# A change to a kernel

A Trainium2 kernel in Tile for eight cores. Each change is traced through the code before it is run; then its result is given, and at the end why.

## The inputs

From the reference program:

~~~python
D_MODEL = 1024
BATCH = 1
SEQ = 512
DEPTH = 2
GRID_W = 64
CTX_LEN = 256
N_MIXERS = 2
N_A_LAYERS = (DEPTH + N_MIXERS - 1) // N_MIXERS
N_B_LAYERS = DEPTH // N_MIXERS
DN_ALPHA = (2.0 * DEPTH) ** 0.25
DN_BETA = (8.0 * DEPTH) ** -0.25
LN_EPS = 1e-5
CHUNK = 128
ROWS_PER_CHUNK = CHUNK // GRID_W
A_WIDTH = D_MODEL
A_HEADS = 8
A_GROUP = A_WIDTH // A_HEADS
GLA_HEADS = 4
GLA_DK = D_MODEL // 2 // GLA_HEADS
GLA_DV = D_MODEL // GLA_HEADS
GLA_QK = GLA_HEADS * GLA_DK
GLA_V = GLA_HEADS * GLA_DV
GLA_GATE_RANK = 16
GLA_TAU = 16.0
GLA_CHUNK = 64
GLA_IN = 2 * GLA_QK + 2 * GLA_V + 2 * GLA_GATE_RANK
PEER_HEADS = 8
PEER_NKEYS = 128
PEER_EXPERTS = PEER_NKEYS * PEER_NKEYS
PEER_QDIM = 128
PEER_HALF = PEER_QDIM // 2
PEER_TOPK = 16
PEER_BLOCK = 128
kernel_name = "hybrid_chunkmlp_gla_peer_prefix_dit"
_drawn_inputs = setup_float32
def setup_float32(seed: int = 0) -> dict:
    key = jax.random.key(0)
    ks = jax.random.split(key, 24)
    f32 = jnp.float32
    def nrm(k, shape, s):
        return jax.random.normal(k, shape, f32) * s
    d = D_MODEL
    return {
        "x": nrm(ks[0], (BATCH, SEQ, d), 1.0),
        "c": nrm(ks[1], (BATCH, d), 1.0),
        "ctx": nrm(ks[2], (BATCH, CTX_LEN, d), 1.0),
        "c_ctx": nrm(ks[3], (d,), 1.0),
        "w_mod": nrm(ks[4], (DEPTH, d, 6 * d), 0.5 * d ** -0.5),
        "b_mod": nrm(ks[5], (DEPTH, 6 * d), 0.01),
        "ln_g": 1.0 + nrm(ks[6], (DEPTH, 2, d), 0.01),
        "ln_b": nrm(ks[7], (DEPTH, 2, d), 0.01),
        "a_w_in": nrm(ks[8], (N_A_LAYERS, d, 2 * A_WIDTH), d ** -0.5),
        "a_norm_g": 1.0 + nrm(ks[9], (N_A_LAYERS, A_WIDTH), 0.01),
        "a_norm_b": nrm(ks[10], (N_A_LAYERS, A_WIDTH), 0.01),
        "a_w_s": nrm(ks[11], (N_A_LAYERS, A_HEADS, CHUNK, CHUNK), CHUNK ** -0.5),
        "a_b_s": 1.0 + nrm(ks[12], (N_A_LAYERS, A_HEADS, CHUNK), 0.01),
        "a_w_out": nrm(ks[13], (N_A_LAYERS, A_WIDTH, d), DN_BETA * A_WIDTH ** -0.5),
        "b_w_in": nrm(ks[14], (N_B_LAYERS, d, GLA_IN), d ** -0.5),
        "b_w_gate": nrm(ks[15], (N_B_LAYERS, 2, GLA_GATE_RANK, GLA_QK), GLA_GATE_RANK ** -0.5),
        "b_gate_bias": nrm(ks[16], (N_B_LAYERS, 2, GLA_QK), 0.01),
        "b_gn_g": 1.0 + nrm(ks[17], (N_B_LAYERS, GLA_V), 0.01),
        "b_w_out": nrm(ks[18], (N_B_LAYERS, GLA_V, d), DN_BETA * GLA_V ** -0.5),
        "p_w_q": nrm(ks[19], (DEPTH, d, PEER_HEADS * PEER_QDIM), d ** -0.5),
        "p_keys": nrm(ks[20], (DEPTH, 2, PEER_NKEYS, PEER_HALF), PEER_HALF ** -0.5),
        "p_u": nrm(ks[21], (DEPTH, PEER_EXPERTS, d), d ** -0.5),
        "p_v": nrm(ks[22], (DEPTH, PEER_EXPERTS, d), DN_BETA),
    }
def setup_float32(seed=0):
    import zlib
    import numpy as np
    out = dict(_drawn_inputs(seed))
    spreads = {}
    factors = {'ctx': 6.189,
     'c_ctx': 8.0,
     'b_mod': 4.544,
     'a_norm_g': 37.309,
     'a_norm_b': 40.541,
     'a_b_s': 42.475,
     'b_w_gate': 3.952,
     'b_gate_bias': 8.0,
     'b_gn_g': 64.0}
    for name, (base, spread) in spreads.items():
        noise = np.random.default_rng([zlib.crc32(name.encode()), seed]).standard_normal(out[name].shape)
        drawn = base * np.exp(spread * noise) if base else spread * noise
        out[name] = __import__('jax').numpy.asarray(drawn.astype(out[name].dtype))
    for name, factor in factors.items():
        out[name] = (out[name] * factor).astype(out[name].dtype)
    return out
def setup_inputs():
    return {k: jnp.asarray(v).astype(jnp.bfloat16) for k, v in setup_float32(0).items()}
~~~

## The kernel

This version passes the check below. Parts that the changes do not touch are left out, as marked.

~~~python
import math
from concourse import mybir, bass
AF = mybir.ActivationFunctionType
OP = mybir.AluOpType
BF = mybir.dt.bfloat16
F32 = mybir.dt.float32
I32 = mybir.dt.int32
U16 = mybir.dt.uint16
GROUPS = [list(range(8))]
ALPHA = 4.0 ** 0.25
EPS = 1e-5
ALL8 = ("core_a", "core_b", "hbm")
# ... lines 13 to 25 left out
class K:
    def __init__(self, tc, ins, outs):
        self.tc, self.nc, self.ins, self.out = tc, tc.nc, ins, outs[0]
    def xchg(self, out, in_, stream=None, **kw):
        with self.tc.collective(replica_groups=GROUPS, shared_outs=[out], sems=1, stream=stream) as cc:
# ... lines 31 to 33 left out
    def xreduce(self, out, in_, pattern, stream=None):
        with self.tc.collective(replica_groups=GROUPS, shared_outs=[out], shared_ins=[in_], sems=1, stream=stream) as cc:
            (recv,) = cc.sems
            inc = cc.remote_dma_broadcast_einops(out, in_, remote_sem=recv, reduce=pattern, op=OP.add)
            cc.wait_inc(recv, inc, acquire=[out], acquire_for_writing=[in_])
    def bk(self):
# ... lines 40 to 45 stand in the diff
        nc, cp = self.nc, self.cp
        ii = tp.tile([128, 128], I32, name="ii")
        nc.gpsimd.iota(ii[:], [[1, 128]], base=0, channel_multiplier=0)
        pi = cp.tile([128, 1], I32, name="pi")
# ... lines 50 to 52 left out
        pf = cp.tile([128, 1], F32, name="pf")
        nc.vector.tensor_copy(pf[:], pi[:])
        self.idf = cp.tile([128, 128], F32, name="idf")
        nc.vector.tensor_scalar(self.idf[:], iof[:], pf[:], None, OP.is_equal)
        self.idb = cp.tile([128, 128], BF, name="idb")
        nc.vector.tensor_copy(self.idb[:], self.idf[:])
        yield
        self.ik = cp.tile([128, 2, 128], I32, name="ik")
        nc.vector.tensor_copy(self.ik[:], ii[:].unsqueeze(1).to_broadcast([128, 2, 128]))
# ... lines 62 to 65 left out
        self.gmask = cp.tile([128, 2, 128], F32, name="gmask")
        nc.vector.tensor_scalar(self.gmask[:, 0, :], iof[:], pf[:], None, OP.is_ge)
        nc.vector.tensor_scalar(self.gmask[:, 1, :], iof[:], pf[:], None, OP.is_le)
        nc.vector.tensor_mul(self.gmask[:], self.gmask[:], same[:].unsqueeze(1).to_broadcast([128, 2, 128]))
        self.csel = cp.tile([128, 2], F32, name="csel")
        nc.vector.tensor_copy(self.csel[:, 1:2], jc[:])
        nc.vector.tensor_scalar(self.csel[:, 0:1], jc[:], -1.0, 1.0, OP.mult, OP.add)
        self.gmex = cp.tile([128, 2, 128], F32, name="gmex")
        nc.vector.tensor_tensor(self.gmex[:], same[:].unsqueeze(1).to_broadcast([128, 2, 128]), self.gmask[:], OP.subtract)
        self.io8 = cp.tile([128, 128, 8], BF, name="io8")
        nc.vector.tensor_copy(self.io8[:], ii[:].unsqueeze(2).to_broadcast([128, 128, 8]))
        self.ones = cp.tile([128, 128], BF, name="ones")
        nc.vector.memset(self.ones[:], 1.0)
        self.inv256 = cp.tile([128, 128], BF, name="inv256")
# ... lines 80 to 88 stand in the diff
        nc, cp, ins = self.nc, self.cp, self.ins
        rows = cp.tile([28, 128], BF, name="crows")
        nc.sync.dma_start(out=rows[0:8, :], in_=ins["c"][:, :].rearrange("o (k p) -> (o k) p", p=128))
        nc.sync.dma_start(out=rows[8:16, :], in_=ins["c_ctx"][:].rearrange("(k p) -> k p", p=128))
        nc.sync.dma_start(out=rows[16:28, :], in_=ins["b_mod"][:, :].rearrange("l (i p) -> (l i) p", p=128))
        return rows
    def vectors(self, rows):
        nc, cp, ins = self.nc, self.cp, self.ins
        ps = self.sm(BF)
        nc.tensor.transpose(ps[:, 0:28], rows[:], self.idb[0:28, 0:28])
        self.bm = cp.tile([128, 12], F32, name="bm")
        nc.vector.tensor_copy(self.bm[:], ps[:, 16:28])
        sc = cp.tile([128, 8, 2], F32, name="sc")
        nc.scalar.activation(sc[:].rearrange("p k g -> p g k"), ps[:, 0:16].rearrange("p (g k) -> p g k", g=2), AF.Silu)
        self.sc4 = cp.tile([128, 8, 4], BF, name="sc4")
        nc.vector.tensor_copy(self.sc4[:, :, 0:2], sc[:])
        nc.vector.tensor_sub(self.sc4[:, :, 2:4], sc[:], self.sc4[:, :, 0:2])
    def vectors2_load(self):
        nc, cp, ins = self.nc, self.cp, self.ins
        rows = cp.tile([67, 128], BF, name="vrows")
# ... lines 109 to 114 left out
    def vectors2(self, rows):
        nc, cp = self.nc, self.cp
        ps = self.sm(BF)
# ... lines 118 to 122 left out
    def mod_load(self, l, gate=None):
# ... lines 124 to 129 left out
    def mod_layer(self, l, wm):
        nc = self.nc
        pm = self.modp.tile([128, 6, 4], F32, name=f"pm{l}")
        for kh in range(2):
# ... lines 134 to 137 left out
            pv = ps[:, 0:24].rearrange("p (i g) -> p i g", g=4)
# ... lines 139 to 149 left out
    def mod_row(self, col, spans, t):
        nc = self.nc
        cb = self.rowp.tile([128, 8, 128], F32, name="cb", tag="cb", bufs=2)
        for g, a, b in spans:
            nc.vector.tensor_copy(cb[:, :, a:b], col[:, :, g:g + 1].to_broadcast([128, 8, b - a]))
        T = spans[-1][2]
        def go():
            for j in range(2):
                ps = self.sm()
                for k in range(4):
                    nc.tensor.matmul(ps[0:T, k * 128:(k + 1) * 128], lhsT=cb[:, j * 4 + k, 0:T], rhs=self.idf[:], start=True, stop=True)
                nc.scalar.copy(t[:, j * 512:(j + 1) * 512], ps[0:T, :])
        return t, go
    def gb(self, l, j, sh, s, name):
        nc = self.nc
        G = self.cp.tile([128, 8, 2], F32, name=name + "G")
        B = self.cp.tile([128, 8, 2], F32, name=name + "B")
        g = self.lng(l, j).unsqueeze(2).to_broadcast([128, 8, 2])
        b = self.lnb(l, j).unsqueeze(2).to_broadcast([128, 8, 2])
        nc.vector.scalar_tensor_tensor(G[:], s, 1.0, g, OP.add, OP.mult)
# ... lines 170 to 189 stand in the diff
    def fill(self, n=16):
# ... lines 191 to 196 stand in the diff
        nc.sync.dma_start(out=kn[:], in_=self.ins["p_keys"][l].rearrange("h k d -> k h d"))
        return kn
    def load_keys(self, l):
        nc = self.nc
        kn = self.kn[l]
        ps = self.sm(BF)
        nc.tensor.transpose(ps[:, 0:128], kn[:].rearrange("p a b -> p (a b)"), self.idb[:])
        if l == 1:
            kb = self.cp.tile([128, 128], BF, name="kb1")
            nc.vector.tensor_copy(kb[:], ps[:, 0:128])
            return kb
        kb = self.cp.tile([128, 256], BF, name=f"kb{l}")
# ... lines 209 to 212 left out
    def rstd(self, out, var, tp, nm):
        v = self.nc.vector
        shp = list(out.shape)
        a = tp.tile(shp, F32, name=nm + "a")
        t = tp.tile(shp, F32, name=nm + "t")
        z = tp.tile(shp, F32, name=nm + "z")
        v.tensor_scalar(a[:], var, EPS, 256.0, OP.add, OP.mult)
        v.tensor_scalar(z[:].bitcast(I32), a[:].bitcast(I32), 1, None, OP.logical_shift_right)
        v.tensor_scalar(z[:].bitcast(I32), z[:].bitcast(I32), -1.0, float(0x5f3759df), OP.mult, OP.add)
        for c, o in ((3.0, z[:]), (12.0, out)):
            if shp[1] == 1:
                v.scalar_tensor_tensor(t[:], z[:], a[:], z[:], OP.mult, OP.mult)
            else:
# ... lines 226 to 232 stand in the diff
            st = self.st[r0:r1]
        else:
            st = self.lnp.tile([96, 2, 6], F32, name="st" + sfx)[r0:r1]
            for j in range(2):
                nc.vector.bn_stats(st[:, j, :], y[r0:r1, j * 512:(j + 1) * 512])
# ... lines 238 to 252 stand in the diff
    def load_lr(self, l, j, T):
        nc = self.nc
        lr = self.lnp.tile([96, 2, 1024], BF, name="lr")
        nc.sync.dma_start(out=lr[0:T, 0, :], in_=self.ins["ln_g"][l, j:j + 1, :].partition_broadcast(T))
        nc.sync.dma_start(out=lr[0:T, 1, :], in_=self.ins["ln_b"][l, j:j + 1, :].partition_broadcast(T))
# ... lines 258 to 263 left out
    def to_hT(self, n, r0, r1, G, B, hi, lo, h32):
        nc = self.nc
        T = r1 - r0
# ... lines 267 to 286 left out
    def chunk_mlp(self, pool, rows, con):
        nc, ins = self.nc, self.ins
# ... lines 289 to 304 left out
        psr = self.sm()
        nc.tensor.matmul(psr[:, 0:128], lhsT=self.ones[:], rhs=wsT[:], start=True, stop=True)
        cst = pool.tile([128, 128], F32, name="cst")
        nc.vector.tensor_scalar(cst[:], psr[:, 0:128], self.vc[:, 65:66], None, OP.mult)
        mr = self.mr0 = self.mod_layer(0, self.wm0)
        mo = self.mo[0:1, 0, 0:1]
        self.after(xn[0:1, 4, 0:1], mo)
        nc.sync.dma_start(out=xn[:, 4:6], in_=ins["ctx"][0].rearrange("(t p) d -> p t d", p=128))
        self.after(wiu[0:1, 0, 0:1], mo)
        nc.sync.dma_start(out=wiu[:], in_=wi_src(0))
        bsb = pool.tile([128, 128], BF, name="bsb")
        self.after(bsb[0:1, 0:1], mo)
        nc.sync.dma_start(out=bsb[:], in_=ins["a_b_s"][0, 0:1, :].partition_broadcast(128))
        xo = self.modp.tile([96, 1024], BF, name="xo")
# ... lines 319 to 327 stand in the diff
            for k in range(8):
                nc.tensor.transpose(ps[:, k * 128:(k + 1) * 128], xn[:, t, k * 128:(k + 1) * 128], self.idb[:])
            eng = nc.scalar.copy if t % 2 else nc.vector.tensor_copy
# ... lines 331 to 335 left out
        nc.vector.tensor_scalar(s1[:], s, 1.0, None, OP.add)
        wsp = self.tabp.tile([128, 4, 8, 256], BF, name="wq", tag="wq", bufs=1)
        whi = [wsp[:, 0], wsp[:, 1]]
        wlo = [wsp[:, 2], wsp[:, 3]]
        w_in = {0: wiu, 128: wiv}
        bcs = lambda g: s1[:, :, g:g + 1].to_broadcast([128, 8, 128])
        def w32(c0, g, act):
            w = pool.tile([128, 8, 128], F32, name="w32", tag="w32", bufs=2)
            if act:
                for k in range(8):
                    nc.scalar.mul(w[:, k, :], w_in[c0][:, k, :], s1[:, k, g:g + 1])
# ... lines 347 to 358 stand in the diff
        hi(128, 1)
        vg = pool.tile([128, 6, 128], F32, name="vg")
        stt = pool.tile([128, 6, 6], F32, name="stt")
        pv = {}
        def vmm(t, w):
            g = 0 if t < 4 else 1
            if w is whi:
                pv[t] = self.bk() if t < 4 else self.sm()
            for k in range(8):
                nc.tensor.matmul(pv[t][:, 0:128], lhsT=xT[:, k, t * 128:(t + 1) * 128], rhs=w[g][:, k, 128:256], start=w is whi and k == 0, stop=False)
        for t in range(4):
            vmm(t, whi)
        psv = self.sm()
# ... lines 372 to 379 stand in the diff
        for t in range(6):
            if t == 4:
                for c in range(4, 6):
# ... lines 383 to 399 stand in the diff
        hi(0, 1)
        bu = pool.tile([128, 4], F32, name="bu")
        nc.vector.tensor_copy(bu[:], psc[:, 0:4])
        bus = pool.tile([128, 2], F32, name="bus")
        nc.vector.tensor_add(bus[:], bu[:, 0:2], bu[:, 2:4])
        lo(0, 1, w32(0, 1, True), nc.vector)
        self.g1[0], go = self.mod_row(mr[:, 2], ((0, 0, 64), (1, 64, 96)), self.modp.tile([96, 1024], F32, name="g1_0"))
        nc.vector.tensor_add(cst[:], cst[:], bsb[:])
        ug = pool.tile([128, 768], F32, name="ug")
        for g, (a, b) in enumerate(((0, 512), (512, 768))):
            ps = self.sm()
            for k in range(8):
                nc.tensor.matmul(ps[:, 0:b - a], lhsT=whi[g][:, k, 0:128], rhs=xT[:, k, a:b], start=k == 0, stop=False)
            for k in range(8):
                nc.tensor.matmul(ps[:, 0:b - a], lhsT=wlo[g][:, k, 0:128], rhs=xT[:, k, a:b], start=False, stop=k == 7)
            nc.scalar.activation(ug[:, a:b], ps[:, 0:b - a], AF.Gelu_apprx_tanh, bias=bus[:, g:g + 1])
        go()
        mv = pool.tile([128, 6, 2], F32, name="mv6")
        for t in range(6):
            nc.vector.bn_aggr(mv[:, t, :], str_[:, :, t * 6:(t + 1) * 6])
        rs = pool.tile([128, 6], F32, name="rs6")
# ... lines 421 to 424 left out
        for t2 in range(0, 8, 2):
# ... lines 426 to 430 left out
            if t2 > 0:
                tp = slice(t2 - 2, t2)
                nc.vector.tensor_sub(vlo[:, tp], vn[:, tp], vhi[:, tp])
        us = pool.tile([128, 768], F32, name="us", tag="w32", bufs=2)
        for a, b in ((0, 4), (4, 6)):
# ... lines 436 to 441 left out
            uv = us[:, a * 128:b * 128]
            nc.vector.scalar_tensor_tensor(uv.rearrange("p (t c) -> p t c", c=128), ps[:, 0:n * 128].rearrange("p (t c) -> p t c", c=128),
                                           self.vc[:, 64:65], cst[:].unsqueeze(1).to_broadcast([128, n, 128]), OP.mult, OP.add)
            nc.vector.tensor_mul(uv, uv, ug[:, a * 128:b * 128])
        uss = pool.tile([128, 8, 2, 96], BF, name="uss")
        for o, w, a in ((0, 64, 0), (64, 32, 512)):
# ... lines 448 to 454 stand in the diff
        self.g2[0] = [r[0] for r in rows]
        self.kb = [self.load_keys(0), self.load_keys(1)]
# ... lines 457 to 470 stand in the diff
        y = self.lnp.tile([96, 1024], F32, name="y")
        self.st = self.lnp.tile([96, 2, 6], F32, name="st")
        for j in range(2):
            cs = slice(j * 512, j * 512 + 512)
            nc.vector.tensor_mul(y[0:T, cs], pss[j][0:T, :], g1[:, cs])
            nc.vector.scalar_tensor_tensor(y[0:T, cs], x[0:T, cs], ALPHA, y[0:T, cs], OP.mult, OP.add)
            nc.vector.bn_stats(self.st[0:T, j, :], y[0:T, cs])
# ... lines 478 to 481 left out
    def rows1(self):
        mr = self.mr1
        self.g1[1], go1 = self.mod_row(mr[:, 2], ((0, 0, 64),), self.cp.tile([64, 1024], BF, name="g1_1"))
        t, go2 = self.mod_row(mr[:, 5], ((0, 0, 128),), self.cp.tile([128, 1024], BF, name="g2_1"))
        self.g2[1] = [t]
        return go1, go2
    def load_v(self, l, gate):
        V = self.tabp.tile([128, 16, 1024], BF, name="V", tag="V", bufs=1)
        for q in range(4):
            self.after(V[0:1, q * 4, 0:1], gate)
            self.nc.sync.dma_start(out=V[:, q * 4:(q + 1) * 4, :], in_=self.ins["p_v"][l, q * 512:(q + 1) * 512, :].rearrange("(e p) d -> p e d", p=128))
        return V
    def peer(self, l, n, lr, T, pool, wp):
        nc, ins = self.nc, self.ins
        hl = pool.tile([128, 2, 8, T], BF, name="hhl", tag="P", bufs=2)
        h32 = pool.tile([128, 8, T], F32, name="h32", tag="P", bufs=2)
        hi, lo = hl[:, 0], hl[:, 1]
        self.to_hT(n, 0, T, *self.GB2[l], hi, lo, h32[:])
        he = self.cp.tile([128, 8, 8 * T], BF, name="he", tag="he", bufs=1)
# ... lines 501 to 507 stand in the diff
        qhl = pool.tile([128, 2, 2, 4 * T], BF, name="qhl", tag="Wr", bufs=2)
        qhi, qlo = qhl[:, 0], qhl[:, 1]
        for b in range(2):
            for h in range(b * 4, b * 4 + 4):
                o = psq[b][:, (h % 4) * T:(h % 4) * T + T]
                for k in range(8):
                    w = self.wq[:, k, h * 128:(h + 1) * 128]
                    nc.tensor.matmul(o, lhsT=w, rhs=hi[:, k, :], start=k == 0, stop=False)
# ... lines 516 to 518 left out
        UT = self.UT
        G = pool.tile([128, 16, 8, T], BF, name="G")
        left = list(range(16))
        def mm1(n):
            for et in left[:n]:
                self.fill(1)
                ps = [self.bk() for _ in range(2 if T == 96 else 1)]
                for k in range(8):
                    w = UT[:, et, k, :]
                    if T == 96:
                        for hf in range(2):
                            nc.tensor.matmul(ps[hf][:, 0:384], lhsT=w, rhs=he[:, 4 * hf:4 * hf + 4, k * T:(k + 1) * T],
                                             start=k == 0, stop=k == 7)
                    else:
                        nc.tensor.matmul(ps[0][:], lhsT=w, rhs=he[:, :, k * T:(k + 1) * T], start=k == 0, stop=k == 7)
                if T == 96:
                    for hf in range(2):
                        nc.scalar.activation(G[:, et, hf * 4:hf * 4 + 4].rearrange("p r t -> p (r t)"), ps[hf][:, 0:384], AF.Gelu_apprx_tanh)
                else:
                    nc.scalar.activation(G[:, et].rearrange("p r t -> p (r t)"), ps[0][:], AF.Gelu_apprx_tanh)
            del left[:n]
        if l == 0:
            Q, H = T, 8
# ... lines 542 to 555 left out
        else:
            Q, H = 128, 4
# ... lines 558 to 582 left out
        cs = wp.tile([Q, H, 50], F32, name="cs")
# ... lines 584 to 610 left out
        nc.vector.tensor_reduce(Z[:], e16[:], mybir.AxisListType.X, OP.add)
        nc.vector.reciprocal(Z[:], Z[:])
        wb = wp.tile([Q, H, 50], BF, name="wb")
        nc.vector.tensor_tensor(wb[:], ec[:], Z[:].unsqueeze(2).to_broadcast([Q, H, 50]), OP.mult)
        wbi = wp.tile([Q, H, 50], I32, name="wbi")
# ... lines 616 to 621 left out
        p16i = p16[:].bitcast(I32).rearrange("p h k -> p (h k)")
        un = wp.tile([Q, 3, H * 16], I32, name="msk", tag="msk")
        nc.vector.tensor_scalar(un[:, 0], p16i, 22, 127, OP.logical_shift_right, OP.bitwise_and)
        nc.vector.tensor_scalar(un[:, 1], p16i, 15, 127, OP.logical_shift_right, OP.bitwise_and)
        nc.vector.tensor_scalar(un[:, 2], p16i, 0x7FFF, None, OP.bitwise_and)
# ... lines 627 to 633 stand in the diff
                nc.tensor.transpose(pst[:, i * 128:i * 128 + T], ub[:, i, :], self.idb[0:T, 0:T])
            else:
                for hh in range(2):
                    pr = slice(hh * 64, hh * 64 + 64)
                    nc.tensor.transpose(pst[pr, i * 128:i * 128 + T], ub[pr, i, :], self.idb[pr, pr])
# ... lines 639 to 642 left out
        wr4 = self.tabp.tile([128, 4, 8, 256], BF, name="wq", tag="wq", bufs=1)
        Wr = {g: wr4[:, g] for g in range(4)}
        for g in order:
            if g >= 4:
                w = pool.tile([128, 8, 256], BF, name="Wr", tag="Wr", bufs=2)
                Wr[g] = w[:]
            Ws = wp.tile([128, 8, 16, 16], BF, name="Ws", tag="Ws", bufs=2)
            for t8 in range(2):
                t0 = g * 16 + t8 * 8
                A = wp.tile([128, 128, 8], BF, name="A", tag="A", bufs=2)
                B = wp.tile([128, 128, 8], BF, name="B", tag="B", bufs=2)
                bc = lambda i: tl[:, i, t0:t0 + 8].unsqueeze(1).to_broadcast([128, 128, 8])
                nc.vector.tensor_tensor(B[:], self.io8[:], bc(1), OP.is_equal)
                nc.vector.tensor_tensor(A[:], self.io8[:], bc(0), OP.is_equal)
                nc.vector.tensor_tensor(A[:], A[:], bc(2), OP.mult)
                for t4 in range(2):
                    ps = self.sm()
                    for tt in range(4):
                        nc.tensor.matmul(ps[:, tt * 128:(tt + 1) * 128], lhsT=B[:, :, t4 * 4 + tt], rhs=A[:, :, t4 * 4 + tt], start=True, stop=True)
                    q = t8 * 8 + t4 * 4
                    nc.scalar.copy(Ws[:].rearrange("p s i t -> p (s i) t")[:, :, q:q + 4], ps[:].rearrange("p (t i) -> p i t", t=4))
            self.xchg(Wr[g], Ws[:].rearrange("p s i t -> p s (i t)"), rearrange="R p S f -> S p R f")
            mm1(1)
        self.Pq = {}
        mm1(len(left) - 1)
# ... lines 668 to 673 stand in the diff
        v = self.nc.vector
        for i in range(0, len(rows), 4):
            part = rows[i:i + 4]
            tmp = wp.tile([Q, 4, 128], F32, name="tk", tag="tk", bufs=1)
            for o, x in part:
                v.max(o[:, 0:8], x)
            for q, (o, x) in enumerate(part):
                v.match_replace(tmp[:, q, 0:n], o[:, 0:8], x, low)
            for q, (o, x) in enumerate(part):
                v.max(o[:, 8:16], tmp[:, q, 0:n])
    def start_P(self, g, G, Wr, pool, e0, e1):
        if g not in self.Pq:
            self.Pq[g] = pool.tile([128, 16, 8, 16], BF, name="P", tag="P", bufs=2)
        self.nc.vector.tensor_mul(self.Pq[g][:, e0:e1], G[:, e0:e1, :, g * 16:(g + 1) * 16], Wr[g][:, :, e0 * 16:e1 * 16].rearrange("p r (i t) -> p i r t", t=16))
    def values(self, l, gs, G, Wr, red, V, pool, nxt):
        nc = self.nc
        for q, g in enumerate(gs):
            P = self.Pq[g]
            n = gs[q + 1] if q + 1 < len(gs) else nxt
            pt = pool.tile([128, 1024], BF, name="pt", tag="pt", bufs=2)
            for j in range(2):
                cs = slice(j * 512, j * 512 + 512)
                ps = self.bk()
                for e in range(16):
                    nc.tensor.matmul(ps[:], lhsT=P[:, e].rearrange("p r t -> p (r t)"),
                                     rhs=V[:, e, cs], start=e == 0, stop=e == 15)
# ... lines 700 to 706 stand in the diff
        nc.gpsimd.memset(wg[:, :, 512:576], 0.0)
        w = ins["b_w_in"][0]
        for o, c, n in ((128, self.head * 128 + 512, 128), (256, self.pid * 128 + 1024, 128), (0, self.head * 128, 128),
                        (384, self.pid * 128 + 2048, 128)):
# ... lines 711 to 715 left out
        for d in range(2):
            nc.sync.dma_start(out=self.wgate[32 * d:32 * d + 16, d * 128:(d + 1) * 128], in_=ins["b_w_gate"][0, d, :, bass.ds(self.head * 128, 128)])
            nc.sync.dma_start(out=self.wgate[48:49, d * 128:(d + 1) * 128], in_=ins["b_gate_bias"][0, d:d + 1, bass.ds(self.head * 128, 128)])
        self.gnh = gp.tile([128, 1], F32, name="gnh")
        nc.gpsimd.tensor_scalar(self.gnh[:], self.vc[:, 66:67], 0.5, None, OP.mult)
    def gla_front(self, n, r0, r1, he, hi, stream):
        self.to_hT(n, r0, r1, *self.GB1, hi, None, None)
        self.xchg(he, hi.rearrange("p k t -> p (k t)"), stream=stream, repeat="R p f -> S p R f")
    def proj(self, o, M, c0, rhs):
        for k in range(8):
            self.nc.tensor.matmul(o, lhsT=self.wg[:, k, c0:c0 + M], rhs=rhs(k), start=k == 0, stop=k == 7)
# ... lines 727 to 730 left out
        ps = self.sm()
# ... lines 732 to 747 left out
        ps = self.sm()
# ... lines 749 to 755 left out
        ps = self.sm(BF)
# ... lines 757 to 759 left out
    def gla_ctx(self, he, gp):
# ... lines 761 to 764 left out
        ps = self.sm()
# ... lines 766 to 768 left out
        ps = self.sm()
# ... lines 770 to 775 left out
        ps = self.sm()
# ... lines 777 to 779 left out
        E = gp.tile([128, 2, 256], F32, name="Ec")
# ... lines 781 to 788 left out
        self.S = [gp.tile([128, 128], F32, name=f"S{d}") for d in range(2)]
        for i in range(4):
            for d in range(2):
                c = i if d == 0 else 3 - i
                pr = slice((c % 2) * 64, (c % 2) * 64 + 64)
                ps = self.sm()
                nc.tensor.matmul(ps[:, 0:128], lhsT=ket[pr, d * 2 + c // 2, :], rhs=vt[pr, c // 2, :], start=True, stop=True)
                if i == 0:
                    nc.vector.tensor_copy(self.S[d][:], ps[:, 0:128])
                else:
                    nc.vector.scalar_tensor_tensor(self.S[d][:], self.S[d][:], dec[:, d, c:c + 1], ps[:, 0:128], OP.mult, OP.add)
    def gla(self, he, xres, wo, pool):
# ... lines 801 to 807 stand in the diff
        self.proj(psk[:], 128, 128, rhs)
        nc.vector.tensor_copy(kf[:], psk[:])
        pb = [self.bk(), self.bk()]
        kin = pool.tile([128, 2, 512], BF, name="kin")
# ... lines 812 to 817 left out
        dec, decx = self.decays(512, sp, pool, "l")
        psv = self.sm()
        self.proj(psv[:], 128, 256, rhs)
        vT = pool.tile([128, 512], BF, name="vT")
# ... lines 822 to 827 stand in the diff
            E2.append(pool.tile([128, 512], F32, name="E", tag="E", bufs=4))
            nc.scalar.activation(E2[d][:], pb[d][:], AF.Exp, scale=1.0 / 16)
            if d == 0:
                decx()
        nc.scalar.copy(vT[:], psv[:])
        nc.scalar.mul(qf[:], psq[:], 128.0 ** -0.5)
        for d in range(2):
            nc.vector.tensor_mul(kin[:, d], kf[:], E2[d][:])
            nc.vector.tensor_tensor(ken[:, d].rearrange("p (n c) -> p n c", c=64), kin[:, d].rearrange("p (n c) -> p n c", c=64),
                                    dec[:, d].unsqueeze(2).to_broadcast([128, 8, 64]), OP.mult)
        for d in range(2):
            E1.append(pool.tile([128, 512], F32, name="E", tag="E", bufs=4))
            nc.scalar.activation(E1[d][:], pb[d][:], AF.Exp, scale=-1.0 / 16)
            nc.gpsimd.tensor_mul(qin[:, d], qf[:], E1[d][:])
# ... lines 842 to 849 stand in the diff
        KV = {}
        def kv(i, d):
            c = i if d == 0 else 7 - i
            KV[d] = self.sm()
            pr = slice((c % 2) * 64, (c % 2) * 64 + 64)
            nc.tensor.matmul(KV[d][:, 0:128], lhsT=ket[pr, d, c // 2, :], rhs=vt[pr, c // 2, :], start=True, stop=True)
        at = [None] * 4
        def att(m):
            ts = slice(m * 128, (m + 1) * 128)
# ... lines 859 to 861 left out
            at[m] = pool.tile([128, 2, 128], BF, name="at", tag="at", bufs=4)
            nc.vector.tensor_tensor(at[m][:], ps[:, 0:256].rearrange("p (d c) -> p d c", d=2), self.gmask[:], OP.mult)
        nc.scalar.activation(th[:], psr[:, 0:512], AF.Tanh, scale=0.5)
        for i in range(8):
# ... lines 866 to 868 left out
            for d in range(2):
                c = i if d == 0 else 7 - i
                S = self.S[d]
                nc.scalar.copy(Sb[:, d, c], S[:])
                if i < 7:
                    nc.vector.scalar_tensor_tensor(S[:], S[:], dec[:, d, c:c + 1], KV[d][:, 0:128], OP.mult, OP.add)
            if i % 2 == 0:
                att(i // 2)
        nc.vector.scalar_tensor_tensor(th[:], th[:], 1.0, psr[:, 0:512], OP.add, OP.mult)
        nc.scalar.activation(snd[:, :, 1, :], th[:].rearrange("p (s t) -> p s t", t=64), AF.Copy, scale=self.gnh[:])
        pso = self.bk()
        for m in range(4):
            ts = slice(m * 128, (m + 1) * 128)
            for d in range(2):
                nc.tensor.matmul(pso[:, ts], lhsT=vt[:, m, :], rhs=at[m][:, d], start=d == 0, stop=False)
            for d in range(2):
                for cc in range(2):
                    c = 2 * m + cc
                    cs = slice(c * 64, (c + 1) * 64)
                    nc.tensor.matmul(pso[:, cs], lhsT=Sb[:, d, c], rhs=qin[:, d, cs], start=False, stop=d == 1 and cc == 1)
# ... lines 889 to 894 stand in the diff
        psm = self.sm()
        for f in range(2):
            nc.tensor.matmul(psm[:, 0:256], lhsT=self.inv256[:], rhs=ov[:, :, f, :], start=f == 0, stop=f == 1)
        oc = pool.tile([128, 4, 2, 64], F32, name="oc")
        mub = psm[:, 0:256].rearrange("p (h t) -> p h t", t=64).unsqueeze(2).to_broadcast([128, 4, 2, 64])
        nc.vector.tensor_tensor(oc[:], ov, mub, OP.subtract)
        sq = pool.tile([128, 4, 2, 64], BF, name="sq")
        nc.scalar.activation(sq[:], oc[:], AF.Square)
        psv = self.sm()
        for f in range(2):
# ... lines 905 to 911 stand in the diff
        for j in range(2):
# ... lines 913 to 919 stand in the diff
        self.after(self.wq[0:1, 0, 0:1], gate)
        self.nc.sync.dma_start(out=self.wq[:], in_=self.ins["p_w_q"][l].rearrange("(k p) d -> p k d", p=128))
    def run(self):
        tc, nc, ins = self.tc, self.nc, self.ins
        self.pid = nc.sync.partition_id()
        self.head = nc.sync.snap(self.pid // 2)
        self.g1, self.g2 = [None, None], [None, None]
        def stage(name, side=None):
# ... lines 928 to 933 stand in the diff
                tc.sbuf_pool(name="tabp", bufs=1) as self.tabp, \
                tc.psum_pool(name="psb", bufs=4) as self.psb, tc.psum_pool(name="pss", bufs=4) as self.pss:
            newy = lambda: self.lnp.tile([96, 1024], F32, name="y")
            newn = lambda: self.lnp.tile([96, 1024], F32, name="n")
            self.modp, pool = stage("modp", "right"), stage("mlp")
            self.rowp = self.modp
            rows = self.vector_load()
# ... lines 941 to 943 left out
            y = self.chunk_mlp(pool, rows, con)
            n = newn()
            self.ln_core(y, n, 0, 96, have=True)
# ... lines 947 to 949 left out
            wp, pool = stage("wp0", "right"), stage("peer0")
            G, Wr, red, V = self.peer(0, n, lr, 96, pool, wp)
            wp.release()
# ... lines 953 to 963 stand in the diff
            self.gla_front(n, 64, 96, hec, gp.tile([128, 8, 32], BF, name="hic")[:], "ctx")
            self.values(0, [2], G, Wr, red, V, pool, 3)
            more = self.gla_ctx(hec, gp)
            next(more)
            self.values(0, [3], G, Wr, red, V, pool, None)
# ... lines 969 to 989 stand in the diff
            lr = self.load_lr(1, 0, 64)
            pool.release()
            gp.release()
            wp, pool = stage("wp1", "right"), stage("peer1")
            G, Wr, red, V = self.peer(1, n, lr, 64, pool, wp)
# ... lines 995 to 1007 stand in the diff
            pool.release()
            wp.release()
def kernel(tc, ins, outs):
    K(tc, ins, outs).run()
~~~

## The check

Each version is built for the chip and then run in the instruction-level simulator with its race detector on. The run must end, and the outputs must be finite and agree with the reference within bounds. A version can fail by a data race, a semaphore race, a deadlock, NaN or inf, wrong values, a read of memory that it has not written, or a refusal by the build. The simulator fills memory that was never written with NaN and refuses most reads of bytes that still belong to an earlier tile. Tile gives a tile its slot at its first write; tiles of one tag take their slots in the order in which the code first writes them, while other ready work may be reordered; a deadlock over slots is found when the kernel is built.

## Change 1, to the kernel above

~~~diff
--- before.py
+++ after.py
@@ -40,6 +40,8 @@
         return self.psb.tile([128, 512], F32, name="bk", tag="bk")
     def sm(self, dt=F32):
         return self.pss.tile([128, 512 if dt == F32 else 1024], dt, name="sm", tag="sm")
+    def table(self, f):
+        self.nc.scalar.activation(self.tdum[0:1, :], self.epst[0:1, :], f)
     def after(self, dst, src):
         self.nc.gpsimd.tensor_copy(dst, src)
     def consts(self, tp):
@@ -80,9 +82,10 @@
         nc.vector.memset(self.inv256[:], 1.0 / 256.0)
         self.epst = cp.tile([128, 1], F32, name="epst")
         nc.vector.memset(self.epst[:], EPS)
+        self.tdum = cp.tile([128, 1], F32, name="tdum")
         par = cp.tile([4, 1], I32, name="par")
         nc.vector.tensor_scalar(par[:], pi[0:4, :], 1, None, OP.bitwise_and)
-        self.sel = cp.tile([4, 2], F32, name="sel")
+        self.sel = cp.tile([4, 2], BF, name="sel")
         nc.vector.tensor_copy(self.sel[:, 1:2], par[:])
         nc.vector.tensor_scalar(self.sel[:, 0:1], self.sel[:, 1:2], -1.0, 1.0, OP.mult, OP.add)
     def vector_load(self):
@@ -170,20 +173,29 @@
         nc.vector.scalar_tensor_tensor(B[:], s, 1.0, b, OP.add, OP.mult)
         nc.vector.tensor_add(B[:], B[:], sh)
         return G, B
-    def load_ut(self, l, gate=None):
+    def load_ut(self, l, gate=None, extra=None, e0=0, ne=0, egate=None):
         nc = self.nc
         UT = self.tabp.tile([128, 16, 8, 128], BF, name="UT", tag="UT", bufs=1)
-        box = []
+        box, ring = {}, []
+        self.box = box
+        def load(us, et):
+            nc.sync.dma_start(out=us, in_=self.ins["p_u"][l, et * 128:(et + 2) * 128, :].rearrange("(a p) d -> p a d", p=128))
+        for i, et in enumerate(range(e0, e0 + ne, 2)):
+            us = extra[:, 2 * i:2 * i + 2, :]
+            self.after(us[0:1, 0, 0:1], egate)
+            load(us, et)
+            box[et] = us
         def unit(et):
-            if et % 2 == 0:
+            if et % 2 == 0 and et not in box:
                 us = self.tabp.tile([128, 2, 1024], BF, name="ust", tag="ust", bufs=2)
-                if gate is not None and et < 4:
+                ring.append(et)
+                if gate is not None and len(ring) <= 2:
                     self.after(us[0:1, 0, 0:1], gate)
-                nc.sync.dma_start(out=us[:], in_=self.ins["p_u"][l, et * 128:(et + 2) * 128, :].rearrange("(a p) d -> p a d", p=128))
-                box.append(us)
+                load(us[:], et)
+                box[et] = us
             ps = self.sm(BF)
             for k in range(8):
-                nc.tensor.transpose(ps[:, k * 128:(k + 1) * 128], box[-1][:, et % 2, k * 128:(k + 1) * 128], self.idb[:])
+                nc.tensor.transpose(ps[:, k * 128:(k + 1) * 128], box[et - et % 2][:, et % 2, k * 128:(k + 1) * 128], self.idb[:])
             nc.scalar.copy(UT[:, et].rearrange("p k e -> p (k e)"), ps[:])
         self.units = [lambda et=et: unit(et) for et in range(16)]
         return UT
@@ -191,6 +203,14 @@
         for u in self.units[:n]:
             u()
         self.units = self.units[n:]
+    def load_ut2(self):
+        self.UT = self.load_ut(1)
+    def ut_extra(self, wov):
+        for et in (4, 6):
+            us = wov[:, 4 + et:6 + et, :]
+            self.after(us[32:64, 0, 0:1], self.redl[:, 0:1])
+            self.nc.sync.dma_start(out=us, in_=self.ins["p_u"][1, et * 128:(et + 2) * 128, :].rearrange("(a p) d -> p a d", p=128))
+            self.box[et] = us
     def keys_load(self, l):
         nc = self.nc
         kn = self.cp.tile([128, 2, 64], BF, name=f"kn{l}")
@@ -226,7 +246,7 @@
                 v.tensor_mul(t[:], z[:], a[:])
                 v.tensor_mul(t[:], t[:], z[:])
             v.scalar_tensor_tensor(o, t[:], c, z[:], OP.subtract, OP.mult)
-    def ln_core(self, y, n, r0, r1, sfx="", have=False):
+    def ln_core(self, y, n, r0, r1, sfx="", have=False, act=True):
         nc = self.nc
         T = r1 - r0
         if have:
@@ -238,15 +258,20 @@
         mv = self.lnp.tile([96, 2], F32, name="mv" + sfx)[r0:r1]
         nc.vector.bn_aggr(mv, st.rearrange("p a b -> p (a b)"))
         rs = self.lnp.tile([96, 1], F32, name="rs" + sfx)[r0:r1]
-        v = nc.vector
-        tt = self.lnp.tile([96, 3], F32, name="nt" + sfx)[r0:r1]
-        a, t, z = tt[:, 0:1], tt[:, 1:2], tt[:, 2:3]
-        v.tensor_scalar(a, mv[:, 1:2], EPS, 256.0, OP.add, OP.mult)
-        v.tensor_scalar(z.bitcast(I32), a.bitcast(I32), 1, None, OP.logical_shift_right)
-        v.tensor_scalar(z.bitcast(I32), z.bitcast(I32), -1.0, float(0x5f3759df), OP.mult, OP.add)
-        for c, o in ((3.0, z), (12.0, rs)):
-            v.scalar_tensor_tensor(t, z, a, z, OP.mult, OP.mult)
-            v.scalar_tensor_tensor(o, t, c, z, OP.subtract, OP.mult)
+        if act:
+            lv = self.lnp.tile([96, 1], F32, name="lv" + sfx)[r0:r1]
+            nc.scalar.activation(lv, mv[:, 1:2], AF.Ln, bias=self.epst[r0:r1, :])
+            nc.scalar.activation(rs, lv, AF.Exp, scale=-0.5)
+        else:
+            v = nc.vector
+            tt = self.lnp.tile([96, 3], F32, name="nt" + sfx)[r0:r1]
+            a, t, z = tt[:, 0:1], tt[:, 1:2], tt[:, 2:3]
+            v.tensor_scalar(a, mv[:, 1:2], EPS, 256.0, OP.add, OP.mult)
+            v.tensor_scalar(z.bitcast(I32), a.bitcast(I32), 1, None, OP.logical_shift_right)
+            v.tensor_scalar(z.bitcast(I32), z.bitcast(I32), -1.0, float(0x5f3759df), OP.mult, OP.add)
+            for c, o in ((3.0, z), (12.0, rs)):
+                v.scalar_tensor_tensor(t, z, a, z, OP.mult, OP.mult)
+                v.scalar_tensor_tensor(o, t, c, z, OP.subtract, OP.mult)
         if n is None:
             return mv[:, 0:1], rs
         nc.vector.tensor_scalar(n[r0:r1, :], y[r0:r1, :], mv[:, 0:1], rs, OP.subtract, OP.mult)
@@ -319,9 +344,10 @@
         nc.sync.dma_start(out=xo[0:64, :], in_=ins["x"][0, bass.ds(self.pid * 64, 64), :])
         nc.sync.dma_start(out=xo[64:96, :], in_=ins["ctx"][0, bass.ds(self.pid * 32, 32), :])
         self.kn = [self.keys_load(l) for l in range(2)]
-        wo = self.tabp.tile([128, 8, 1024], BF, name="V", tag="V", bufs=1)
+        wov = self.tabp.tile([128, 16, 1024], BF, name="V", tag="V", bufs=1)
+        wo = wov[:, 0:8]
         self.after(wo[0:1, 0, 0:1], mr[0:1, 0, 0, 0:1])
-        nc.sync.dma_start(out=wo[:], in_=ins["a_w_out"][0].rearrange("(k p) d -> p k d", p=128))
+        nc.sync.dma_start(out=wo, in_=ins["a_w_out"][0].rearrange("(k p) d -> p k d", p=128))
         xT = self.cp.tile([128, 8, 768], BF, name="he", tag="he", bufs=1)
         def xt(t):
             ps = self.sm(BF)
@@ -347,12 +373,14 @@
             else:
                 nc.gpsimd.tensor_mul(w[:], w_in[c0][:], bcs(g))
             return w
-        def hi(c0, g):
-            nc.vector.tensor_mul(whi[g][:, :, c0:c0 + 128], w_in[c0][:], bcs(g))
+        def hi(c0, g, n=1):
+            for k in range(0, 8, 8 // n):
+                ks = slice(k, k + 8 // n)
+                nc.vector.tensor_mul(whi[g][:, ks, c0:c0 + 128], w_in[c0][:, ks, :], bcs(g)[:, ks, :])
         def lo(c0, g, w, eng):
             eng.tensor_sub(wlo[g][:, :, c0:c0 + 128], w[:], whi[g][:, :, c0:c0 + 128])
-        hi(128, 0)
-        wv = [w32(128, 0, True), w32(128, 1, False)]
+        hi(128, 0, 2)
+        wv = [w32(128, 0, False), w32(128, 1, True)]
         shs = pool.tile([128, 8, 4], BF, name="shs")
         nc.vector.tensor_copy(shs[:, :, 0:2], sh)
         nc.vector.tensor_sub(shs[:, :, 2:4], sh, shs[:, :, 0:2])
@@ -372,8 +400,9 @@
         for k in range(8):
             nc.tensor.matmul(psv[0:4, 0:128], lhsT=shs[:, k, :], rhs=wiv[:, k, :], start=k == 0, stop=k == 7)
         lo(128, 0, wv[0], nc.vector)
-        bv = pool.tile([4, 128], F32, name="bv")
-        nc.vector.tensor_copy(bv[:], psv[0:4, 0:128])
+        bv = pool.tile([4, 2, 128], BF, name="bv")
+        nc.vector.tensor_copy(bv[:, 0], psv[0:4, 0:128])
+        nc.vector.tensor_sub(bv[:, 1], psv[0:4, 0:128], bv[:, 0])
         for t in range(4, 6):
             xt(t)
         lo(128, 1, wv[1], nc.vector)
@@ -383,17 +412,19 @@
                     vmm(c, whi)
             g = 0 if t < 4 else 1
             vmm(t, wlo)
-            nc.tensor.matmul(pv[t][:, 0:128], lhsT=self.sel[0:4, g:g + 1].to_broadcast([4, 128]), rhs=bv[:], start=False, stop=True)
+            for h in range(2):
+                nc.tensor.matmul(pv[t][:, 0:128], lhsT=self.sel[0:4, g:g + 1].to_broadcast([4, 128]), rhs=bv[:, h], start=False, stop=h == 1)
             nc.scalar.activation(vg[:, t, :], pv[t][:, 0:128], AF.Gelu_apprx_tanh)
             if t == 1:
                 hi(0, 0)
             nc.vector.bn_stats(stt[:, t, :], vg[:, t, :])
         str_ = pool.tile([128, 8, 36], F32, name="str")
+        self.usr = pool.tile([128, 8, 192], BF, name="usr")
         self.xchg(str_[:], stt[:].rearrange("p a b -> p (a b)"), repeat="R p f -> S p R f")
         wu = w32(0, 0, False)
         lo(0, 0, wu, nc.gpsimd)
         wm1 = self.mod_load(1, str_[0:1, 0, 0:1])
-        self.UT = self.load_ut(0, str_[0:1, 0, 0:1])
+        self.UT = self.load_ut(0, self.usr[0:1, 0, 0:1], wov[:, 8:16], 0, 8, str_[0:1, 0, 0:1])
         psc = self.sm()
         for k in range(8):
             nc.tensor.matmul(psc[:, 0:4], lhsT=wiu[:, k, :], rhs=shs[:, k, :], start=k == 0, stop=k == 7)
@@ -448,7 +479,7 @@
             sv = us[:, a:a + 8 * w].rearrange("p (s t) -> p s t", t=w)
             nc.scalar.copy(uss[:, :, 0, o:o + w], sv)
             nc.vector.tensor_sub(uss[:, :, 1, o:o + w], sv, uss[:, :, 0, o:o + w])
-        usr = pool.tile([128, 8, 192], BF, name="usr")
+        usr = self.usr
         self.xchg(usr[:], uss[:].rearrange("p s h t -> p s (h t)"), rearrange="R p S f -> S p R f")
         self.wq_load(0, usr[0:1, 0, 0:1])
         rows = [self.mod_row(mr[:, 5], ((g, 0, 128),), self.cp.tile([128, 1024], BF, name=f"g2_0{g}")) for g in range(2)]
@@ -457,14 +488,16 @@
         self.GB2 = [self.gb(0, 0, mr[:, 3], mr[:, 4], "m02"), None]
         rows[0][1]()
         self.mr1 = self.mod_layer(1, wm1)
+        self.fill(4)
+        self.table(AF.Ln)
         pss = [self.bk(), self.bk()]
         for j in range(2):
             for r in range(8):
                 for h in range(2):
                     nc.tensor.matmul(pss[j][0:96, :], lhsT=usr[:, r, h * 96:(h + 1) * 96],
                                      rhs=wo[:, r, j * 512:(j + 1) * 512], start=r == 0 and h == 0, stop=r == 7 and h == 1)
-        rows[1][1]()
-        self.fill(2)
+        self.fill(3)
+        self.go0 = rows[1][1]
         return self.ysum(pss, self.g1[0], xo, 96)
     def ysum(self, pss, g1, x, T):
         nc = self.nc
@@ -501,7 +534,9 @@
         self.xchg(he[:], hi.rearrange("p k t -> p (k t)"), repeat="R p f -> S p R f")
         V = self.load_v(l, he[0:1, 0, 0:1])
         if l == 0:
-            self.fill(1)
+            self.go0()
+            self.fill(3)
+            self.table(AF.Gelu_apprx_tanh)
             self.mods1(self.mr1)
         self.resid(n, lr, T)
         psq = [self.bk(), self.bk()]
@@ -627,7 +662,7 @@
         ub = wp.tile([Q, 3, H * 16], BF, name="ub")
         nc.vector.tensor_copy(ub[:, 0:2], un[:, 0:2])
         nc.vector.tensor_copy(ub[:, 2].bitcast(U16), un[:, 2])
-        mm1(3 if l == 0 else 5)
+        mm1(4 if l == 0 else 7)
         pst = self.sm(BF)
         for i in range(3):
             if l == 0:
@@ -668,6 +703,7 @@
         self.start_P(order[0], G, Wr, pool, 0, 8)
         mm1(1)
         red = self.lnp.tile([96, 1024], BF, name="red")
+        self.redl = red[32:64, :]
         self.start_P(order[0], G, Wr, pool, 8, 16)
         return G, Wr, red, V
     def top16(self, rows, wp, Q, n, low):
@@ -700,7 +736,10 @@
                 if j == 0 and n is not None:
                     self.start_P(n, G, Wr, pool, 0, 16)
                 nc.vector.tensor_mul(pt[:, cs], ps[:], self.g2[l][g // 4][:, cs])
-            self.xreduce(red[g * 16:(g + 1) * 16, :], pt[:], "R (S j) f -> S j f", stream="red")
+                if g == 3:
+                    self.xreduce(red[g * 16:(g + 1) * 16, cs], pt[:, cs], "R (S j) f -> S j f", stream="red")
+            if g != 3:
+                self.xreduce(red[g * 16:(g + 1) * 16, :], pt[:], "R (S j) f -> S j f", stream="red")
     def load_gla(self, gp):
         nc, ins = self.nc, self.ins
         wg = self.wg = gp.tile([128, 8, 576], BF, name="wg")
@@ -801,7 +840,6 @@
         nc, ins = self.nc, self.ins
         rhs = lambda k: he[:, :, k * 64:(k + 1) * 64]
         glT = self.gl_proj(512, rhs, pool, "l")
-        self.fill(1)
         sp = self.gates(512, glT, pool, "l")
         kf = pool.tile([128, 512], F32, name="kf")
         psk = self.sm()
@@ -822,6 +860,8 @@
         vt = pool.tile([128, 4, 128], BF, name="vt")
         psq = self.bk()
         self.proj(psq[:], 128, 0, rhs)
+        psr = self.bk()
+        self.proj(psr[:], 128, 384, rhs)
         qf = pool.tile([128, 512], F32, name="qf")
         E2, E1 = [], []
         for d in range(2):
@@ -842,8 +882,6 @@
         self.tokmajor(ken[:, 0], 4, ket[:, 0])
         self.tokmajor(vT[:], 4, vt[:])
         self.tokmajor(ken[:, 1], 4, ket[:, 1])
-        psr = self.bk()
-        self.proj(psr[:], 128, 384, rhs)
         snd = pool.tile([128, 8, 2, 64], BF, name="snd")
         th = pool.tile([128, 512], F32, name="E", tag="E", bufs=4)
         Sb = pool.tile([128, 2, 8, 128], BF, name="Sb")
@@ -889,6 +927,7 @@
         nc.vector.tensor_copy(snd[:, :, 0, :], pso[:, 0:512].rearrange("p (s t) -> p s t", t=64))
         rc = pool.tile([128, 8, 2, 64], BF, name="rc")
         self.xchg(rc[:].rearrange("p r a t -> p r (a t)"), snd[:].rearrange("p s a t -> p s (a t)"), rearrange="R p S f -> S p R f")
+        self.table(AF.Ln)
         self.fill(2)
         ov = rc[:, :, 0, :].rearrange("p (h f) t -> p h f t", f=2)
         rvw = rc[:, :, 1, :].rearrange("p (h f) t -> p h f t", f=2)
@@ -905,7 +944,10 @@
             nc.tensor.matmul(psv[:, 0:256], lhsT=self.inv256[:], rhs=sq[:, :, f, :], start=f == 0, stop=f == 1)
         nc.gpsimd.tensor_mul(oc[:], oc[:], rvw)
         ve = pool.tile([128, 256], F32, name="veg")
-        self.rstd(ve[:], psv[:, 0:256], pool, "vg")
+        lv = pool.tile([128, 256], F32, name="lvg")
+        nc.scalar.activation(lv[:], psv[:, 0:256], AF.Ln, bias=self.epst[:])
+        nc.scalar.activation(ve[:], lv[:], AF.Exp, scale=-0.5)
+        self.fill(2)
         yr = pool.tile([128, 4, 2, 64], BF, name="yr")
         nc.vector.tensor_tensor(yr[:], oc[:], ve[:].rearrange("p (h t) -> p h t", t=64).unsqueeze(2).to_broadcast([128, 4, 2, 64]), OP.mult)
         pss = [self.bk(), self.bk()]
@@ -913,7 +955,7 @@
             for r in range(8):
                 nc.tensor.matmul(pss[j][0:64, :], lhsT=yr[:, r // 2, r % 2, :], rhs=wo[:, r, j * 512:(j + 1) * 512],
                                  start=r == 0, stop=r == 7)
-        self.fill(4)
+        self.fill(2)
         return self.ysum(pss, self.g1[1], xres, 64)
     def wq_load(self, l, gate):
         self.wq = self.tabp.tile([128, 8, 1024], BF, name="wq", tag="wq", bufs=1)
@@ -928,6 +970,12 @@
             return tc.alloc_tile_pool(name=name, bufs=1, side=side, reuse_waits="tile")
         def add_res(y, xres, red, r0, r1):
             nc.vector.scalar_tensor_tensor(y[r0:r1, :], xres[r0:r1, :], ALPHA, red[r0:r1, :], OP.mult, OP.add)
+        def add_lat(y, xres, red):
+            self.st = self.lnp.tile([96, 2, 6], F32, name="st")
+            for j in range(2):
+                cs = slice(j * 512, j * 512 + 512)
+                nc.vector.scalar_tensor_tensor(y[0:64, cs], xres[0:64, cs], ALPHA, red[0:64, cs], OP.mult, OP.add)
+                nc.vector.bn_stats(self.st[0:64, j, :], y[0:64, cs])
         ET = mybir.EngineType
         with tc.manual_schedule(engines={ET.PE, ET.Activation, ET.DVE}), \
                 tc.sbuf_pool(name="cp", bufs=1) as self.cp, tc.sbuf_pool(name="lnp", bufs=1) as self.lnp, \
@@ -953,11 +1001,11 @@
             gp = stage("gp", "right")
             self.load_gla(gp)
             lr = self.load_lr(0, 1, 64)
-            self.UT = self.load_ut(1)
+            self.load_ut2()
             self.values(0, [4, 5, 0], G, Wr, red, V, pool, 1)
             y = newy()
             add_res(y, n, red, 64, 96)
-            self.ln_core(y, n, 64, 96, "c")
+            self.ln_core(y, n, 64, 96, "c", act=False)
             self.values(0, [1], G, Wr, red, V, pool, 2)
             he = self.cp.tile([128, 8, 768], BF, name="he", tag="he", bufs=1)
             hel, hec = he[:, :, 256:768], he[:, :, 0:256]
@@ -969,21 +1017,25 @@
             next(more)
             self.rowp = gp
             gos = self.rows1()
-            add_res(y, n, red, 0, 64)
-            self.ln_core(y, n, 0, 64)
-            for go in gos:
-                go()
+            gos[0]()
+            gos[1]()
             self.fill(1)
+            self.table(AF.Ln)
+            wov = self.tabp.tile([128, 16, 1024], BF, name="V", tag="V", bufs=1)
+            self.ut_extra(wov)
+            add_lat(y, n, red)
+            self.ln_core(y, n, 0, 64, have=True)
             self.gla_front(n, 0, 64, hel, gp.tile([128, 8, 64], BF, name="hil")[:], None)
+            self.table(AF.Softplus)
             next(more, None)
             xres = self.resid(n, lr, 64)
             pool.release()
             pool = stage("gla")
-            wo = self.tabp.tile([128, 8, 1024], BF, name="V", tag="V", bufs=1)
+            wo = wov[:, 0:8]
             self.after(wo[0:1, 0, 0:1], hel[0:1, 0, 0:1])
-            nc.sync.dma_start(out=wo[:], in_=ins["b_w_out"][0].rearrange("(k p) d -> p k d", p=128))
+            nc.sync.dma_start(out=wo, in_=ins["b_w_out"][0].rearrange("(k p) d -> p k d", p=128))
             self.wq_load(1, hel[0:1, 0, 0:1])
-            self.fill(4)
+            self.fill(6)
             y = self.gla(hel, xres, wo, pool)
             n = newn()
             self.ln_core(y, n, 0, 64, have=True)
@@ -995,13 +1047,15 @@
             lr = self.load_lr(1, 1, 64)
             self.values(1, [0, 1, 2, 3], G, Wr, red, V, pool, None)
             y = newy()
-            add_res(y, n, red, 0, 64)
-            rs = self.ln_core(y, None, 0, 64)
+            self.table(AF.Ln)
+            add_lat(y, n, red)
+            rs = self.ln_core(y, None, 0, 64, have=True)
             fo = pool.tile([64, 1024], BF, name="fo")
             fr = pool.tile([64, 2, 8, 512], BF, name="G", tag="G")
-            for j in range(2):
-                cs = slice(j * 512, j * 512 + 512)
+            halves = [slice(0, 512), slice(512, 1024)]
+            for cs in halves:
                 nc.vector.scalar_tensor_tensor(n[0:64, cs], y[0:64, cs], rs[0], lr[0:64, 0, cs], OP.subtract, OP.mult)
+            for j, cs in enumerate(halves):
                 nc.vector.scalar_tensor_tensor(fo[:, cs], n[0:64, cs], rs[1], lr[0:64, 1, cs], OP.mult, OP.add)
                 self.xchg(fr[:, j], fo[:, cs], stream=("red", None)[j], repeat="R p f -> S p R f")
                 nc.sync.dma_start(out=self.out[0][:, cs].rearrange("(r p) d -> p r d", p=64), in_=fr[:, j])
~~~

### Trace

1. Hunks in order.
- `table()`: a 1-element ScalarE activation from `epst` into the new `cp` tile `tdum`.
- `sel` becomes bf16.
- `load_ut`: dict `box`, optional `extra` storage, and a gate for the first two ring tiles.
- `load_ut2` and `ut_extra` are new.
- `ln_core`: Ln/Exp path by default.
- `chunk_mlp`: `V` tile `wov` of 16 rows, split `hi`, bf16 pair `bv`, early `self.usr`, prefetch of p_u tiles 0 to 7, more fills, and `rows[1]`'s `go` deferred as `go0`.
- `peer`: `go0`, `fill(3)`, `mm1(4/7)`, `redl`.
- `values`: group 3 reduces by halves.
- `gla`: `psr` moved earlier, Ln/Exp rstd, fills moved.
- `run`: `add_lat`, `wov` for layer 1, and loops split at the end.

2. `table`: `epst` is memset in `consts`, and both operands are partition 0. `tdum` is only written. The Ln input is 1e-5, which is finite. Table sets change only cost here, because the Trainium skill says the back end places a load before each activation that needs one.

3. `sel`: `tensor_copy(self.sel[:, 1:2], par[:])` gives 0 or 1, and 1 - x is also 0 or 1, exact in bf16. `bv[:,0]` is the rounded sum. `tensor_sub(bv[:,1], psv, bv[:,0])` has one PSUM input and one SBUF input, which is legal. The matmul now has bf16 on both sides, K = 4, two passes, with `stop=h == 1`. The hi+lo residue is about 2^-17 relative. The values agree.

4. Layer 0 prefetch: `range(0, 8, 2)` gives et 0, 2, 4, 6 and `extra[:, 0:2]`, `2:4`, `4:6`, `6:8`, which are wov rows 8 to 15. `wo` is rows 0 to 7. No overlap. Unit 5 reads `box[4][:, 1]`, which is expert tile 5. Right. Unit 8 is the first to take a `ust` slot, unit 10 the second, and both slots are free.

5. Does `load_v(0)` take the only `V` slot while unit 7 still needs wov? Printed fills: 4, then 3, so units 0 to 6 run in `chunk_mlp`. `load_v` then comes in `peer`, before `fill(3)`, which holds unit 7. V's first write is a GpSimd copy, and it must wait until unit 7's transposes have read wov. Those transposes are on PE after `to_hT` and `go0`. Neither of these reads V; the first V reader is `values`. GpSimd is absent from the manual-schedule set `{PE, Activation, DVE}`, so unit 8's `after` need not stand behind V's. V waits for unit 7, and nothing before unit 7 waits for V. There is no cycle.

6. `go0` reads `cb`, a `rowp` = `modp` tile, from inside `peer`, and unit 8 reads `self.usr`, an `mlp` tile, there too. Where those pools are released lies in lines left out (947 to 949 probably). Is a late access tolerated? The passing code ran `fill(2)`, units 0 and 1, and then `fill(1)` in `peer`: unit 2 has `et < 4` and so read `str_`, also an `mlp` tile. An access of that kind was therefore already traced late and handled, with releases following all of a tile's accessors. That covers `usr` directly.

7. Can `cb` then form a cycle? Its reader `go0` is on PE, while tiles placed over it would be in the right-hand `wp0`. The wp tiles in printed lines (`cs`, `wb`, `A` and `B` among them) are written after `go0` in code. `hl`, `h32` and `he`, written before it, belong to peer0 (other side) and `cp`. `go0`'s `ps = self.sm()` needs a slot freed by ScalarE or DVE copies earlier in order. Its result `g2_0(1)` is a `cp` tile, first used by group 4 in `values`, after `go0`. Ordered, with the hidden release lines as the remaining doubt.

8. Can `usr` form one? Unit 8's and unit 10's gate copies need only a free `ust` slot and written `usr`. A peer0 tile over `usr` waits for these two GpSimd copies, and they wait on no peer0 tile.

9. `ln_core`: rstd = exp(-0.5 ln(var+eps)). The bias `epst[r0:r1]` is used with 0:96 or 0:64, and the 64:96 call keeps `act=False`. The old Newton form scaled by 256 with constants 3 and 12 gives the same quantity. In `gla`, `lv` and `ve` are [128,256] and `psv` has those columns; the result replaces `rstd`'s with the same meaning.

10. `add_lat`: `self.st` is rewritten for rows 0:64, both j, and `ln_core(have=True)` reads `self.st[0:64]`. The rows match. The Ln path takes its variance from this.

11. Group 3 reduce: j=0 sends `pt[:, 0:512]` into `red[48:64, 0:512]` after the DVE write of that half; j=1 does the other. Each xreduce has its own receive wait with `acquire=[out]`, so all 1024 columns are written. Group 3 is last in layer 1's list and alone in layer 0.

12. `ut_extra`: et=4 gives wov rows 8:10, et=6 gives 10:12. The `after` copies [32,1] from red partitions 32:64 to the same partitions, SBUF to SBUF. Red rows 32:47 come from group 2 and 48:63 from group 3, both already issued; `redl` is set in `peer(0)`. `self.box` is layer 1's dict, since `load_ut2` ran before. Printed fills then are unit 0, followed by `fill(6)` with units 1 to 6, so 4 and 5 find `box[4]`. Unit 7 runs in `gla`'s `fill(2)`, before `load_v(1)`. The first write of this wov waits for V(0), last read by `values(0,[3])`, earlier on PE. Rows 12 to 15 are never read.

13. PSUM in `gla`: tag `bk` has 4 slots: pb0, pb1, psq, psr. Next is `pso`, which needs one of the four free, such as pb0. Its last readers are the Exp activations for E1, issued before `pso` in ScalarE order and fed by no `pso` data. `att` lines 859 to 861 are left out, but `psr` was live across that loop before too. `psm` and `psv` are `sm` slots read before or beside the fills; `fill(2)` after the Exp has `psv` already consumed by Ln.

14. `mm1(4/7)`: slices clip at the list's end, and `mm1(len(left)-1)` with an empty list does `left[:-1]`, which is empty. Every et takes one fill first; 10 units (13 in layer 1) run ahead, so UT is written before each read. `start_P` reads G only after it.

15. End: n's two halves are written, then fo, xchg and output per half, with slices unchanged.

16. Weighing: no certain fault. The riskiest new access is `go0` reading `cb` after its pool's probable release. It is closed, less than fully, by the old `after(us[0:1, 0, 0:1], gate)` of unit 2, which read `str_` in the same late position. Next is unit 7 against V's slot, closed by PE order. The forecast is that the version passes.

Verdict before the run: it passes the check (chance of passing: 77 in 100).

### Result

The version passed the check.

## Why change 1 passed

A near version was refused by the build:

~~~text
AssertionError: TensorCopy input 0 (red_1956) accesses 1 partitions starting at partition 48; an SBUF/PSUM operand of a non-DMA instruction must start at partition 0 (up to 128 partitions), 64 (up to 64) or 32 or 96 (up to 32)
~~~

From that version to this one:

~~~diff
--- before.py
+++ after.py
@@ -209,5 +209,5 @@
         for et in (4, 6):
             us = wov[:, 4 + et:6 + et, :]
-            self.after(us[0:1, 0, 0:1], self.redl[0:1, 0:1])
+            self.after(us[32:64, 0, 0:1], self.redl[:, 0:1])
             self.nc.sync.dma_start(out=us, in_=self.ins["p_u"][1, et * 128:(et + 2) * 128, :].rearrange("(a p) d -> p a d", p=128))
             self.box[et] = us
@@ -704,5 +704,5 @@
         mm1(1)
         red = self.lnp.tile([96, 1024], BF, name="red")
-        self.redl = red[48:64, :]
+        self.redl = red[32:64, :]
         self.start_P(order[0], G, Wr, pool, 8, 16)
         return G, Wr, red, V
~~~

The easiest place to break is the gate on the early `p_u` loads into `wov`. The copy must read bytes of `red` that the last layer-0 reductions deliver, and it must also be a legal GpSimd operand. The message states the rule: a non-DMA SBUF/PSUM operand starts at partition 0, 64, 32 or 96, and from 32 or 96 it may span at most 32.

The near version had `self.redl = red[48:64, :]` and read `self.redl[0:1, 0:1]`. That is one partition starting at 48, which is exactly what the message refuses. Here `self.redl = red[32:64, :]` with `self.after(us[32:64, 0, 0:1], self.redl[:, 0:1])` starts both operands at 32 and spans 32.

The range still includes rows 48 to 63, which `values(0, [3], ...)` reduces into, as well as group 2's rows 32 to 47. Column 0 lies in group 3's first half, so the copy waits for that half's count, not the second's. The DMA that follows rewrites the copied elements of `us`, so the gate leaves no wrong data.

The slot itself is safe: `V` has `bufs=1`, and layer 0's last reads of it, in `values(0, [3], ...)`, come earlier in PE order.

The trace in hindsight. The forecast was right. Step 12 decided it: it set both operands at partitions 32:64 and named groups 2 and 3 as writers, though it never stated the start-partition rule. Step 14's counts hold by the printed fills: layer 0 fills 4 + 3 + 3 = 10 and layer 1 fills 1 + 6 + 2 + 2 + 2 = 13, the `fill(2)` after the exchange included. Steps 6 and 7 rested on left-out release lines and on a likeness to the old unit 2; step 13 on the left-out `att` lines. The pass settles those doubts for build and simulator only; no chip run is shown.

To carry over. When a compute-engine copy serves as an ordering gate on a slice of a tile, check that both operands start at partition 0, 32, 64 or 96 within the allowed span, and that the slice still covers the bytes whose arrival it must wait for.
